# A change to a kernel

A Trainium2 kernel in raw Bass. Each change is traced through the code before it is run; then its result is given, and at the end why.

## The inputs

From the reference program:

~~~python
D_MODEL = 1024
BATCH = 1
SEQ = 256
DEPTH = 2
GRID_W = 64
CTX_LEN = 256
HEAD_DIM = 64
ROPE_THETA = 10000.0
Q_BLOCK = 128
MLA_HEADS = 8
MLA_Q_RANK = 256
MLA_KV_RANK = 128
MLA_NOPE = 64
MLA_ROPE = 32
MLA_V = 64
SWA_HEADS = 8
SWA_KV_HEADS = 2
SWA_GROUP = SWA_HEADS // SWA_KV_HEADS
WINDOW = 128
DIFF_HEADS = D_MODEL // (2 * HEAD_DIM)
D_FF = 2816
ALPHA = (2 * DEPTH) ** 0.25
BETA = (8 * DEPTH) ** -0.25
LN_EPS = 1e-5
RMS_EPS = 1e-6
NEG_INF = -1e30
N_EVEN = (DEPTH + 1) // 2
N_ODD = DEPTH // 2
EVEN_Q_SIZES = (MLA_Q_RANK, SWA_HEADS * HEAD_DIM)
EVEN_KV_SIZES = (MLA_KV_RANK, MLA_ROPE, SWA_KV_HEADS * HEAD_DIM, SWA_KV_HEADS * HEAD_DIM)
EVEN_Q_COLS = sum(EVEN_Q_SIZES)
EVEN_IN = EVEN_Q_COLS + sum(EVEN_KV_SIZES)
EVEN_OUT = MLA_HEADS * MLA_V + SWA_HEADS * HEAD_DIM
DIFF_QK_COLS = DIFF_HEADS * 2 * HEAD_DIM
ODD_IN = 3 * DIFF_QK_COLS
ODD_OUT = DIFF_HEADS * 2 * HEAD_DIM
DEPTH_2 = 1
D_MIX = 2 * D_MODEL
D_SSD = D_MIX // 2
D_SC = D_MIX - D_SSD
CHUNK = 128
def setup_inputs(seed=0):
    out = dict(first_inputs(seed))
    for name, value in second_inputs(seed + 1).items():
        if name != "x":
            out[name + "_2"] = value
    return out
def setup_inputs(seed=0):
    import zlib
    import numpy as np
    out = dict(_drawn_inputs(seed))
    spreads = {}
    factors = {'b_mod': 4.126,
     'ffn_conv_b': 6.977,
     'mla_q_norm': 8.0,
     'mla_w_qb': 3.184,
     'mla_kv_norm': 8.0,
     'swa_sink': 8.0,
     'diff_lam_q1': 3.116,
     'diff_lam_k2': 5.614,
     'diff_subln_g': 35.689,
     'sc_norm_2': 3.288,
     'norm_ffn_2': 2.896,
     'router_group_b_2': 33.216,
     'router_expert_b_2': 3.875,
     'norm_final_2': 22.785}
    for name, (base, spread) in spreads.items():
        noise = np.random.default_rng([zlib.crc32(name.encode()), seed]).standard_normal(out[name].shape)
        drawn = base * np.exp(spread * noise) if base else spread * noise
        out[name] = __import__('jax').numpy.asarray(drawn.astype(out[name].dtype))
    for name, factor in factors.items():
        out[name] = (out[name] * factor).astype(out[name].dtype)
    return out
~~~

## The kernel

This version passes the check below. Parts that the changes do not touch are left out, as marked.

~~~python
import math
from contextlib import ExitStack
import numpy as np
import concourse.bass as bass
from concourse import mybir
F32 = mybir.dt.float32
F32R = mybir.dt.float32r
ALU = mybir.AluOpType
ACT = mybir.ActivationFunctionType
AX = mybir.AxisListType
D = 1024
F = 2816
NF = F // 128
S = 256
NT = 272
TOFF = [0, 16, 144]
TLEN = [16, 128, 128]
NE = 16
ALPHA = 4.0 ** 0.25
LAM_INIT = 0.8 - 0.6 * math.exp(-0.3)
NEG = -1e30
SLOTS = 3
SLOT = 2048
SPLITS = 3
ARENA = 16800
HALF = NF // 2
CAP = 128
def vec_layout():
    at, n = {}, 0
    for name, cols in (
            ("bmod0", 48), ("bmod1", 48),
            ("ln1g0", 8), ("ln1b0", 8), ("ln2g0", 8), ("ln2b0", 8),
            ("ln1g1", 8), ("ln1b1", 8), ("ln2g1", 8), ("ln2b1", 8),
            ("cw0", 66), ("cw1", 66), ("cb0", 22), ("cb1", 22),
            ("qnorm", 2), ("kvnorm", 1), ("subln", 1),
            ("nmix", 8), ("scw", 64), ("scb", 16), ("dskip", 8), ("ssdn", 8),
            ("shw", 24), ("shn", 8), ("nffn", 8), ("nfin", 8),
            ("dtb", 16), ("alog", 16), ("rb", 20), ("sink", 8), ("lam", 256),
            ("cond", 16), ("rw", 160), ("wdt", 128)):
        at[name] = (n, cols)
        n += cols
    return at, n
def const_layout():
    at, n = {}, 0
    for name, cols in (
            ("ident", 128), ("o1024", 128), ("o256", 128), ("o128", 128), ("blk64", 128),
            ("ones", 128), ("tri", 128), ("sfx", 128), ("r128", 128), ("r96", 128),
            ("maska", 128), ("maskb", 128),
            ("cos128", 256), ("sin128", 256), ("cos96", 256), ("sin96", 256),
            ("rank", 4), ("eps5", 1), ("eps6", 1), ("sel4", 2), ("slot", 128)):
        at[name] = (n, cols)
        n += cols
    return at, n
def rope_table(dim):
    row = np.repeat(np.arange(S // 64), 64).astype(np.float32)
    col = np.tile(np.arange(64), S // 64).astype(np.float32)
# ... lines 57 to 63 left out
def rope_perm(dim):
    q = dim // 4
    r = np.zeros((dim, dim), np.float32)
    for i in range(q):
        for b in (0, 2 * q):
            r[b + q + i, b + i] = -1.0
            r[b + i, b + q + i] = 1.0
    return r
def consts():
    at, n = const_layout()
    c = np.zeros((128, n), np.float32)
    def put(name, v):
        o, k = at[name]
        c[:v.shape[0], o:o + v.shape[1]] = v
    i = np.arange(128)
    put("ident", np.eye(128, dtype=np.float32))
    put("o1024", np.full((128, 128), 1 / 1024, np.float32))
    put("o256", np.full((128, 128), 1 / 256, np.float32))
    put("o128", np.full((128, 128), 1 / 128, np.float32))
    put("blk64", (i[:, None] // 64 == i[None, :] // 64).astype(np.float32) / 64)
    put("ones", np.ones((128, 128), np.float32))
    put("tri", (i[:, None] <= i[None, :]).astype(np.float32))
    put("sfx", (i[:, None] > i[None, :]).astype(np.float32))
    r128 = np.zeros((128, 128), np.float32)
    r128[:64, :64] = r128[64:, 64:] = rope_perm(64)
    put("r128", r128)
    r96 = np.zeros((128, 128), np.float32)
    r96[64:96, 64:96] = rope_perm(32)
    put("r96", r96)
    put("maska", np.where(i[None, :] <= i[:, None], 0, NEG).astype(np.float32))
    put("maskb", np.where(i[None, :] >= i[:, None], 0, NEG).astype(np.float32))
    c64, s64 = rope_table(64)
    put("cos128", np.concatenate([c64, c64]))
    put("sin128", np.concatenate([s64, s64]))
    c32, s32 = rope_table(32)
    put("cos96", np.concatenate([np.ones((64, S), np.float32), c32]))
    put("sin96", np.concatenate([np.zeros((64, S), np.float32), s32]))
    put("rank", np.tile(np.array([[4, 3, 2, 1]], np.float32), (128, 1)))
    put("sel4", np.array([[1, 0], [0, 1], [1, 0], [0, 1]], np.float32))
    put("slot", np.tile(np.where(i < CAP, i + 1, 0).astype(np.float32), (128, 1)))
    put("eps5", np.full((128, 1), 1e-5, np.float32))
    put("eps6", np.full((128, 1), 1e-6, np.float32))
    return c
QPERM = [h + 4 * k for h in range(4) for k in range(2)]
RAW = ("qb", "kvb")
def chunk_plan():
    p = [(("mod", 0, i), 2048) for i in range(8)]
    p += [(("abin", 0), 2048), (("abin", 1), 2048), (("abin", 2), 2048), (("abin", 3), 8 * 160), (("abin", 4), 2048)]
    p += [(("kvb", 0), 768)]
    for half in range(2):
        p += [(("qb", half), 768)] + [(("kvb", 1), 256)] * half
        p += [(("mod", 0, i), 2048) for i in range(8 + 8 * half, 16 + 8 * half)]
    p += [(("about", i), 2048) for i in range(4)]
    p += ffn_plan(0)
    p += [(("din", (4 + i) % 12), 2048) for i in range(12)]
    p += [(("dout", i), 2048) for i in range(4)]
    p += ffn_plan(1)
    p += [(("win", i), 2048) for i in range(24)]
    p += [(("wout", half, i), 2048) for half in (1, 0) for i in range(4)]
    for e in range(NE + 1):
        if e < NE:
            p += [((kind, e, i), 2048) for kind in ("eg", "eu") for i in range(2)]
        if e:
            p += [(("ed", e - 1, i), 2048) for i in range(2)]
    return p
def ffn_plan(l):
    p = []
    for half in range(2):
# ... lines 132 to 139 left out
def pack_k(w):
    k, m = w.shape
    return w.reshape(k // 128, 128, m).transpose(1, 0, 2).reshape(128, -1)
def host_chunk(x, key):
    kind = key[0]
    if kind == "mod":
        i, half = divmod(key[2], 2)
# ... lines 147 to 166 left out
        l, half, j = key[1:]
# ... lines 168 to 173 left out
    if kind == "win":
        w = x["w_in_2"][0]
        bch = w[:, 3088:].reshape(D, 3, 8, 128).transpose(0, 2, 1, 3).reshape(D, 3072)
        i = key[1]
        return pack_k(w[:, 256 * i:256 * i + 256] if i < 12 else bch[:, 256 * (i - 12):256 * (i - 12) + 256])
    if kind == "wout":
        half, i = key[1:]
        return pack_k(x["w_out_2"][0][1024 * half:1024 * half + 1024, 256 * i:256 * i + 256])
    if kind in ("eg", "eu"):
        w = x["expert_w_gate_2" if kind == "eg" else "expert_w_up_2"][0, key[1]]
        return pack_k(w[512 * key[2]:512 * key[2] + 512])
    if kind == "ed":
        return pack_k(x["expert_w_down_2"][0, key[1]][256 * key[2]:256 * key[2] + 256])
def host_vec(x):
    at, n = vec_layout()
    v = np.zeros((128, n), np.float32)
    def cols(a):
        return np.asarray(a).reshape(-1, 128).T
    def put(name, a):
        o, k = at[name]
        v[:, o:o + k] = a
    for l in range(2):
        put(f"bmod{l}", cols(x["b_mod"][l]))
        for nm in ("ln1", "ln2"):
            put(f"{nm}g{l}", cols(x[f"{nm}_g"][l]))
            put(f"{nm}b{l}", cols(x[f"{nm}_b"][l]))
        put(f"cw{l}", cols(x["ffn_conv_w"][l]))
        put(f"cb{l}", cols(x["ffn_conv_b"][l]))
    put("qnorm", cols(x["mla_q_norm"][0]))
    put("kvnorm", cols(x["mla_kv_norm"][0]))
    put("subln", cols(x["diff_subln_g"][0]))
    put("nmix", cols(x["norm_mix_2"][0]))
    put("scw", cols(x["ssd_conv_w_2"][0]))
    put("scb", cols(x["ssd_conv_b_2"][0]))
    put("dskip", cols(np.repeat(x["D_skip_2"][0], 64)))
    put("ssdn", cols(x["ssd_norm_2"][0]))
    put("shw", cols(x["sc_conv_w_2"][0]))
    put("shn", cols(x["sc_norm_2"][0]))
    put("nffn", cols(x["norm_ffn_2"][0]))
    put("nfin", cols(x["norm_final_2"]))
    put("dtb", x["dt_bias_2"][0][None])
    put("alog", x["A_log_2"][0][None])
    put("rb", np.concatenate([x["router_group_b_2"][0], x["router_expert_b_2"][0]])[None])
    put("sink", x["swa_sink"][0][None])
    put("lam", np.concatenate([x["diff_lam_q1"][0], x["diff_lam_k1"][0],
                               x["diff_lam_q2"][0], x["diff_lam_k2"][0]])[None])
    put("cond", np.stack([cols(x["c"][0]), cols(x["c_ctx"])], -1).reshape(128, 16))
    put("rw", pack_k(np.concatenate([x["router_group_w_2"][0], x["router_expert_w_2"][0]], 1)))
    put("wdt", pack_k(x["w_in_2"][0][:, 3072:3088]))
    return v
class Queue:
    def __init__(self, sem):
        self.sem, self.n, self.items, self.seen = sem, 0, [], {}
    def wait(self, *toks):
        for t in toks:
            if t is not None and self.seen.get(t[0].name, 0) < t[1]:
                self.seen[t[0].name] = t[1]
                self.items.append((None, t))
    def do(self, fn, *toks, sig=True):
        self.wait(*toks)
        if sig:
            self.n += 1
        self.items.append((fn, sig))
        return (self.sem, self.n) if sig else None
    @property
    def last(self):
        return (self.sem, self.n) if self.n else None
    def emit(self, eng, first=0, end=None):
        for fn, a in self.items[first:end]:
            if fn is None:
                eng.wait_ge(a[0], a[1])
            else:
                ins = fn(eng)
                if a:
                    ins.then_inc(self.sem, 1)
def build(nc, wts, xin, meta, vecs, csts, out):
    vat, nv = vec_layout()
    cat, ncst = const_layout()
    plan = chunk_plan()
    with ExitStack() as ctx:
        sb = lambda name, shape: ctx.enter_context(nc.sbuf_tensor(name, shape, F32))
        sem = lambda name: ctx.enter_context(nc.semaphore(name))
        ring = sb("ring", [128, SLOTS * SLOT])
        X = sb("X", [128, 8, 512])
        XF = X.rearrange("p a b -> p (a b)")
        HH, HL = (ctx.enter_context(nc.sbuf_tensor(n, [128, 16 * NT], F32R)) for n in ("HH", "HL"))
        WH, WL = (ctx.enter_context(nc.sbuf_tensor(n, [128, SPLITS * SLOT], F32R)) for n in ("WH", "WL"))
        csr = ctx.enter_context(nc.sbuf_tensor("csr", [128, 8, 4], F32R))
        base = nc.sbuf_base
        arena = sb("arena", [128, ARENA])
        PARTS = nc.alloc_sbuf_tensor_at("parts", [128, 2 * HALF * 512], F32R, offset=base)
        vec = sb("vec", [128, nv])
        cst = sb("cst", [128, ncst])
        modv = [sb(f"modv{l}", [128, 48, 2]) for l in range(2)]
        scond = sb("scond", [128, 8, 2])
        mrow = sb("mrow", [4, 512])
        fold = sb("fold", [128, 8, 8])
        lnc = sb("lnc", [128, 4, 8])
        small = sb("small", [128, 256])
        MT = sb("MT", [128, 128])
        flag = ctx.enter_context(nc.sbuf_tensor("flag", [128, 1], mybir.dt.int32))
        ps = ctx.enter_context(nc.psum_tensor("ps", [128, 8, 512], F32))
        pe, act, dve, pool = (Queue(sem(n)) for n in ("s_pe", "s_act", "s_dve", "s_pool"))
        s_w = [sem(f"s_w{i}") for i in range(SLOTS)]
        s_v, s_c, s_x, s_m, s_out = (sem(n) for n in ("s_v", "s_c", "s_x", "s_m", "s_out"))
        VEC, CST, XIN, META = (s_v, 16), (s_c, 16), (s_x, 16), (s_m, 16)
        def V(name, i=0, n=1):
            return vec[:, vat[name][0] + i:vat[name][0] + i + n]
        def C(name, n=None):
            return cst[:, cat[name][0]:cat[name][0] + (n or cat[name][1])]
        ident = C("ident")
        EPS5, EPS6 = C("eps5"), C("eps6")
# ... lines 286 to 288 left out
        def take(keep=False):
            while bank_at[0] % 8 in kept:
                bank_at[0] += 1
            b = bank_at[0] % 8
            bank_at[0] += 1
            if keep:
                kept.add(b)
            pe.wait(bank_free[b])
            return b
        def free(b, tok):
            kept.discard(b)
            bank_free[b] = tok
# ... lines 301 to 306 left out
        def landed(n):
            return (s_w[n % SLOTS], 16 * (n // SLOTS + 1))
        def raw(n):
            a = (n % SLOTS) * SLOT
            return ring[:, a:a + plan[n][1]]
# ... lines 312 to 321 left out
        def chunk(*key):
            n = chunk_at[0]
            assert plan[n][0] == key, (plan[n], key)
            chunk_at[0] += 1
            for i in range(n, min(n + SPLITS, len(plan))):
                if i not in split_of and plan[i][0][0] not in RAW:
                    q = split_at[0] - SPLITS
                    if q < 0 or q in split_free:
                        split_chunk(i)
            if key[0] in RAW:
                pe.wait(landed(n))
                return raw(n)
            pe.wait(split_tok[n])
            return split_of[n][1:]
        def chunk_done():
            n = chunk_at[0] - 1
            if plan[n][0][0] in RAW:
                slot_free[n] = pe.last
            else:
                split_free[split_of[n][0]] = pe.last
        def mm(o, lhsT, rhs, start, stop, *toks, sig=False):
            return pe.do(lambda e: e.matmul(o, lhsT, rhs, start=start, stop=stop), *toks, sig=sig)
        def mm3(o, w, cols, x, k, nk, *toks, sig=False):
            mm(o, w[0][:, cols], x[0], k == 0, False, *toks)
            mm(o, w[0][:, cols], x[1], False, False)
            return mm(o, w[1][:, cols], x[0], False, k == nk - 1, sig=sig)
        def tr(o, i, idn, *toks, sig=False):
            return pe.do(lambda e: e.transpose(o, i, idn), *toks, sig=sig)
        def A(o, i, f, *toks, **kw):
            return act.do(lambda e: e.activation(o, i, f, **kw), *toks)
        def TT(o, a, b, op, *toks):
            return dve.do(lambda e: e.tensor_tensor(o, a, b, op), *toks)
        def TS(o, a, s1, s2, op0, op1, *toks):
            if s2 is None:
                return dve.do(lambda e: e.tensor_scalar(o, a, s1, None, op0), *toks)
            return dve.do(lambda e: e.tensor_scalar(o, a, s1, s2, op0, op1), *toks)
        def STT(o, a, s, b, op0, op1, *toks):
            return dve.do(lambda e: e.scalar_tensor_tensor(out=o, in0=a, scalar=s, in1=b, op0=op0, op1=op1), *toks)
        def CP(o, a, *toks):
            return dve.do(lambda e: e.tensor_copy(o, a), *toks)
        def RMAX(o, a, *toks):
            return dve.do(lambda e: e.tensor_reduce(o, a, AX.X, ALU.max), *toks)
        def RECIP(o, a, *toks):
            return dve.do(lambda e: e.reciprocal(o, a), *toks)
        def split(dst, src, *toks):
            t = A(dst[0], src, ACT.Copy, *toks)
            return TT(dst[1], src, dst[0].bitcast(F32), ALU.subtract, t, *toks)
        def parts(n, width):
            h = lambda t, a: t[:, a:a + n * width].rearrange("p (a b) -> p a b", a=n)
            return h(HH, 0), h(HL, 0)
        def at(p, k, *cols):
            return tuple(t[(slice(None), k) + (cols or (slice(None),))] for t in p)
        top = [0]
        def area(*shape):
            n = int(np.prod(shape))
            a = arena[:, top[0]:top[0] + n]
            top[0] += n
            assert top[0] <= ARENA, top[0]
            if len(shape) == 1:
                return a
            if len(shape) == 2:
                return a.rearrange("p (a b) -> p a b", a=shape[0])
            return a.rearrange("p (a b c) -> p a b c", a=shape[0], b=shape[1])
        def new_phase():
            top[0] = 0
            now = [pe.last, act.last, dve.last, pool.last]
            for q in (pe, act, dve, pool):
                q.wait(*now)
        pe.wait(VEC, CST)
        act.wait(VEC, CST)
        dve.wait(VEC, CST)
        t_cond = A(scond.rearrange("p a b -> p (a b)"), V("cond", 0, 16), ACT.Silu)
        t_cond = A(csr[:, :, 0:2], scond[:, :, :], ACT.Copy, t_cond)
        t_cond = TT(csr[:, :, 2:4], scond[:, :, :], csr[:, :, 0:2].bitcast(F32), ALU.subtract, t_cond)
        mod_tok = {}
        mod_bank = [None]
        row_free = [None]
        def mod_chunk(l, i):
            i, half = divmod(i, 2)
            w = chunk("mod", l, 2 * i + half)
            if half == 0:
                mod_bank[0] = take(keep=True)
            b = mod_bank[0]
            for k in range(4):
                for p in range(2):
                    t = mm(ps[0:4, b, :], csr[:, 4 * half + k, :], w[p][:, 512 * k:512 * k + 512],
                           half == k == p == 0, half == 1 and k == 3 and p == 1, t_cond, sig=(k == 3 and p == 1))
            chunk_done()
            if half == 0:
                return
            t = A(mrow[:, :], ps[0:4, b, :], ACT.Copy, t, row_free[0])
            free(b, t)
            b = take()
            for m in range(4):
                t = mm(ps[:, b, 2 * m:2 * m + 2], mrow[0:4, 128 * m:128 * m + 128], C("sel4")[0:4, :], True, True, t,
                       sig=(m == 3))
            row_free[0] = t
            bm = V(f"bmod{l}", 4 * i, 4).unsqueeze(2).to_broadcast([128, 4, 2])
            o = modv[l][:, 4 * i:4 * i + 4, :]
            t = TT(o, ps[:, b, 0:8].rearrange("p (m s) -> p m s", s=2), bm, ALU.add, t)
            free(b, t)
            if i in (2, 3, 8, 9):
                t = TS(o, o, 1.0, None, ALU.add, None, t)
            mod_tok[l, i // 2] = t
        def halves(n):
            return ((0, 0, 256), (1, 256, 512)) if n == 512 else ((0, 0, 256),)
        def fold_mod(l, sc, sh, gname, bname, lg):
            t = None
            for s in range(2):
                TT(fold[:, s, :], V(f"{gname}{lg}", 0, 8), modv[l][:, sc:sc + 8, s], ALU.mult, mod_tok[l, sc // 8])
                t = TT(fold[:, 4 + s, :], V(f"{bname}{lg}", 0, 8), modv[l][:, sc:sc + 8, s], ALU.mult)
                t = TT(fold[:, 2 + s, :], fold[:, 4 + s, :], modv[l][:, sh:sh + 8, s], ALU.add, t, mod_tok[l, sh // 8])
            TS(lnc[:, 0, :], V(f"{gname}{lg}", 0, 8), ALPHA, None, ALU.mult, None)
            return TS(lnc[:, 1, :], V(f"{bname}{lg}", 0, 8), ALPHA, None, ALU.mult, None)
        def layer_norm(y, ytok, bm, mtok, n, hout, xout, gtok, lat_only=False):
            SQ, T8, U8 = area(3, n), area(8, n), area(3, n)
            RS, SD = area(n), area(n)
            sqf, uf = [None] * 3, [None] * 3
            bv = take(keep=True)
            for j in range(8):
                c = TT(y[:, j, :], y[:, j, :], ps[:, bm, 0:n], ALU.subtract, mtok)
                q = A(SQ[:, j % 3, :], y[:, j, :], ACT.Square, c, sqf[j % 3])
                v = mm(ps[:, bv, 0:n], C("o1024"), SQ[:, j % 3, :], j == 0, j == 7, q, sig=True)
                sqf[j % 3] = v
            free(bm, c)
            s = A(SD, ps[:, bv, 0:n], ACT.Sqrt, v, bias=EPS5, scale=1.0)
            free(bv, s)
            r = RECIP(RS, SD, s)
            htok, xtok = [], []
            if hout is None:
                for j in range(8):
                    t = STT(T8[:, j, :], y[:, j, :], V("ln2g1", j), RS, ALU.mult, ALU.mult, r)
                    xtok.append(A(xout[:, j, 16:NT], T8[:, j, :], ACT.Identity, t, bias=V("ln2b1", j), scale=1.0))
                return None, xtok
            for j in range(8):
                for s, a, e in halves(n):
                    t = STT(T8[:, j, a:e], y[:, j, a:e], fold[:, s, j:j + 1], RS[:, a:e], ALU.mult, ALU.mult, r, gtok)
                for s, a, e in halves(n):
                    t = A(hout[0][:, j, a:e], T8[:, j, a:e], ACT.Identity, t, bias=fold[:, 2 + s, j:j + 1], scale=1.0)
                for s, a, e in halves(n):
                    h = STT(hout[1][:, j, a:e], T8[:, j, a:e], fold[:, 2 + s, j:j + 1],
                            hout[0][:, j, a:e].bitcast(F32), ALU.add, ALU.subtract, t)
                htok.append(h)
            nx = 256 if lat_only else n
            pool.wait(r, htok[7])
            for j in range(8):
                u = U8[:, j % 3, 0:nx]
                t = pool.do(lambda e, u=u, j=j: e.tensor_tensor(u, y[:, j, 0:nx], RS[:, 0:nx], ALU.mult), uf[j % 3])
                uf[j % 3] = A(y[:, j, 0:nx], u, ACT.Identity, t, gtok, scale=lnc[:, 0, j:j + 1], bias=lnc[:, 1, j:j + 1])
                xtok.append(uf[j % 3])
            return htok, xtok
        def out_proj(key, nk, src, stok, n, mt_per, l, gt, nxt, mean=True):
            ytok = []
            bm = take(keep=True) if mean else None
            def mean_of(j):
                return mm(ps[:, bm, 0:n], C("o1024"), X[:, j, 0:n], j == 0, j == 7, ytok[j], sig=(j == 7))
            for i in range(8 // mt_per):
                w = chunk(*key, i)
                c = nk and (w[0].shape[1] // nk)
                for m in range(mt_per):
                    j = i * mt_per + m
                    b = take()
                    for k in range(nk):
                        t = mm3(ps[:, b, 0:n], w, slice(c * k + 128 * m, c * k + 128 * m + 128), at(src, k, slice(0, n)),
                                k, nk, stok[k], sig=(k == nk - 1))
                    for s, a, e in halves(n):
                        y = STT(X[:, j, a:e], ps[:, b, a:e], modv[l][:, gt + j, s:s + 1], X[:, j, a:e],
                                ALU.mult, ALU.add, t, mod_tok[l, gt // 8], nxt[j])
                    free(b, y)
                    ytok.append(y)
                    if mean and j:
                        mean_of(j - 1)
                chunk_done()
            t = mean_of(7) if mean else None
            return ytok, bm, t
        def ffn(l, htok, xtok, n):
            new_phase()
            area(2 * HALF * 512)
            h2 = lambda a: PARTS[:, a * HALF * 512:a * HALF * 512 + HALF * n].rearrange("p (a b) -> p a b", a=HALF)
            H2 = (h2(0), h2(1))
            H = parts(8, n)
            T = area(3, n)
            SG = area(3, n)
            tfree = [None] * 3
            sfree = [None] * 3
            nh = n // 256
            for half in range(2):
                stok = []
                down = pe.last if half else None
                for i in range(HALF):
                    f = HALF * half + i
                    z = f % 3
                    w = chunk("gu", l, f)
                    bg, bu = take(), take()
                    for k in range(8):
                        tg = mm3(ps[:, bg, 0:n], w, slice(256 * k, 256 * k + 128), at(H, k), k, 8, htok[k], sig=(k == 7))
                    for k in range(8):
                        tu = mm3(ps[:, bu, 0:n], w, slice(256 * k + 128, 256 * k + 256), at(H, k), k, 8, sig=(k == 7))
                    chunk_done()
                    cw = lambda a: V(f"cw{l}", 22 * a + f, 1)
                    g3 = ps[:, bg, 0:n].rearrange("p (s t) -> p s t", s=nh)
                    t3 = T[:, z, :].rearrange("p (s t) -> p s t", s=nh)
                    t = A(T[:, z, :], ps[:, bg, 0:n], ACT.Identity, tg, tfree[z], scale=cw(1), bias=V(f"cb{l}", f))
                    t = STT(t3[:, :, 1:256], g3[:, :, 0:255], cw(0), t3[:, :, 1:256], ALU.mult, ALU.add, t)
                    t = STT(t3[:, :, 0:255], g3[:, :, 1:256], cw(2), t3[:, :, 0:255], ALU.mult, ALU.add, t)
                    free(bg, t)
                    t = A(SG[:, z, :], T[:, z, :], ACT.Silu, t, sfree[z])
                    tfree[z] = t
                    t = TT(SG[:, z, :], SG[:, z, :], ps[:, bu, 0:n], ALU.mult, t, tu)
                    free(bu, t)
                    t = split(at(H2, i), SG[:, z, :], t, down)
                    sfree[z] = t
                    stok.append(t)
                    if l == 0:
                        mod_chunk(1, f)
                if l == 0 and half:
                    mod_chunk(1, 22)
                    mod_chunk(1, 23)
                ytok, bm, mt = out_proj(("down", l, half), HALF, H2, stok, n, 1, l, 40, xtok, half == 1)
                xtok = ytok
            return ytok, bm, mt
        def steps(jobs, stages):
            depth = len(stages)
            state = [None] * len(jobs)
            for i in range(len(jobs) + depth - 1):
                for d, st in enumerate(stages):
                    j = i - d
                    if 0 <= j < len(jobs):
                        state[j] = st(j, jobs[j], state[j])
                yield i
        def run_jobs(jobs, stages):
            for _ in steps(jobs, stages):
                pass
        act.wait(XIN)
        dve.wait(XIN)
        for i in range(8):
            mod_chunk(0, i)
        HP = parts(8, 512)
        QS = area(4, 512)
        KS = area(512)
        KV = area(512)
        KR = area(512)
        QN = area(2, 512)
        QM = area(4, 512)
        KM = area(4, 512)
        VM = area(4, 512)
        VS = area(4, 128)
        TMP = area(2, 512)
        early = top[0]
        QA = area(2, 512)
        SQ = area(2, 512)
        RS = area(512)
        HT = area(3, 512)
        top[0] = early
        P = area(2, 2, 512)
        PT = area(2, 4, 256)
        htok, t_ax, ht_free = [], [], [None] * 3
# ... lines 579 to 586 left out
        def proj(w, c0, m, n=512):
            b = take()
            c = w[0].shape[1] // 8
            for k in range(8):
                t = mm3(ps[0:m, b, 0:n], w, slice(c * k + c0, c * k + c0 + m), at(HP, k, slice(0, n)), k, 8, htok[k],
                        sig=(k == 7))
            return b, t
        def keep_proj(dst, w, c0, m, n=512):
            b, t = proj(w, c0, m, n)
            t = A(dst, ps[0:m, b, 0:n], ACT.Copy, t)
            free(b, t)
            return t
# ... lines 599 to 612 left out
        def rms_low(src, toks, n, ones, gname, dst):
# ... lines 614 to 619 left out
            r = RECIP(RS[:, :], RS[:, :], s)
            act.wait(r)
            r = [STT(dst(m), src(m), V(gname, m), RS[:, :], ALU.mult, ALU.mult, r) for m in range(n)]
            act.wait(r[-1])
            return r
        w = chunk("abin", 0)
# ... lines 626 to 659 left out
        def mla_keys(w, i, h):
            b = take()
            t = mm(ps[0:64, b, :], w[:, 64 * i:64 * i + 64], KV[:, :], True, True, kv_tok[0], sig=True)
            km_tok[h % 4] = A(KM[0:64, h % 4, :], ps[0:64, b, :], ACT.Copy, t)
            free(b, km_tok[h % 4])
# ... lines 665 to 685 left out
        for m in range(4):
            qs_tok[m] = rope(QS[:, m, :], 128, "r128", "cos128", "sin128", qs_tok[m])
        act.wait(o_after)
        dve.wait(o_after)
        OP = HP
        mx, nm, sm, rv, es = (small[:, 16 * a:16 * a + 16] for a in range(5))
# ... lines 692 to 755 left out
        def att_pv(j, job, et):
# ... lines 757 to 772 left out
            if second:
                q0 = 0 if lat else 256
                hi, lo = at(OP, ot, slice(q0, q0 + 256))
                e = A(hi, ps[:, b, 0:256], ACT.Copy, t)
                e = TT(lo, ps[:, b, 0:256], hi.bitcast(F32), ALU.subtract, e)
                free(b, e)
                o_tok[ot] = e
            if j % 2 == 1 and mod_left:
                mod_chunk(0, mod_left.pop(0))
            return None
        stages = [att_scores, att_trans, att_pv]
        pairs = lambda h: [x for lat in (1, 0) for x in (("mla", h, lat), ("mla", h + 1, lat))]
        mod_left = list(range(8, 16))
        run_jobs(pairs(0) + pairs(2), stages)
        while mod_left:
            mod_chunk(0, mod_left.pop(0))
        w = chunk("qb", 1)
        act.wait(pe.last)
        dve.wait(pe.last)
        for h in range(4, 8):
            mla_queries(w, h - 4, h)
        chunk_done()
        w = chunk("kvb", 1)
        for h in range(4, 8):
            mla_keys(w, h - 4, h)
        chunk_done()
        mod_left = list(range(16, 24))
        run_jobs(pairs(4) + pairs(6) + [("swa", h, lat) for m in range(4) for lat in (1, 0) for h in (m, m + 4)], stages)
        while mod_left:
            mod_chunk(0, mod_left.pop(0))
        ytok, bm, mt = out_proj(("about",), 8, OP, o_tok, 512, 2, 0, 16, t_ax)
        t_f = fold_mod(0, 32, 24, "ln1g", "ln1b", 0)
        new_phase()
        htok, xtok = layer_norm(X, ytok, bm, mt, 512, parts(8, 512), None, t_f)
        ytok, bm, mt = ffn(0, htok, xtok, 512)
        t_f = fold_mod(1, 8, 0, "ln2g", "ln2b", 0)
        new_phase()
        htok, xtok = layer_norm(X, ytok, bm, mt, 512, parts(8, 512), None, t_f, lat_only=True)
        new_phase()
        Kd = area(8, 512)
        Vd = area(4, 1024)
        Qd = X[:, :, 256:512]
        TMP = area(2, 512)
        tmp_free = [None, None]
        P = area(2, 2, 512)
        PA = area(2, 2, 512)
        PT = area(2, 4, 256)
# ... lines 820 to 863 left out
        t_lam = TS(lm[:, 5:6], lm[:, 4:5], -LAM_INIT, None, ALU.add, None, tl)
        act.wait(o_after)
        dve.wait(o_after)
        OD = parts(8, 256)
        p_free = [None, None]
# ... lines 869 to 928 left out
        SQD = PA.rearrange("p a b c -> p (a b c)")
        RSD = P.rearrange("p a b c -> p (a b c)")
        act.wait(pe.last, dve.last)
        sq = [A(SQD[:, 256 * h:256 * h + 256], Qd[:, h, :], ACT.Square, od_tok[h]) for h in range(8)]
        rs = []
        for a in range(4):
            b = take()
            t = mm(ps[:, b, :], C("o128"), SQD[:, 512 * a:512 * a + 512], True, True, sq[2 * a + 1], sig=True)
            s = A(RSD[:, 512 * a:512 * a + 512], ps[:, b, :], ACT.Sqrt, t, bias=EPS6, scale=1.0)
            free(b, s)
            rs.append(s)
        for a in range(4):
            r = RECIP(RSD[:, 512 * a:512 * a + 512], RSD[:, 512 * a:512 * a + 512], rs[a])
            for h in (2 * a, 2 * a + 1):
                t = STT(Qd[:, h, :], Qd[:, h, :], sg, RSD[:, 256 * h:256 * h + 256], ALU.mult, ALU.mult, r, t_sg)
                od_tok[h] = split(at(OD, h), Qd[:, h, :], t)
        ytok, bm, mt = out_proj(("dout",), 8, OD, od_tok, 256, 2, 1, 16, xtok)
        t_f = fold_mod(1, 32, 24, "ln1g", "ln1b", 1)
        new_phase()
        XL = X[:, :, 0:256]
        R = XF[:, 0:8 * NT].rearrange("p (a b) -> p a b", a=8)
        htok, xtok = layer_norm(XL, ytok, bm, mt, 256, parts(8, 256), None, t_f)
        ytok, bm, mt = ffn(1, htok, xtok, 256)
        new_phase()
        _, xtok = layer_norm(XL, ytok, bm, mt, 256, None, R, None)
        act.wait(META)
        for j in range(8):
            t = A(R[:, j, 0:16], MT[:, 16 * j:16 * j + 16], ACT.Copy, xtok[-1])
        rtok = [t] * 8
        YP = parts(16, NT)
# ... lines 959 to 968 left out
        ZS = area(8, NT)
        XC = area(16, NT)
        YC = area(8, NT)
        XD = area(3, 1024)
        CBm = area(4, 656)
        EE = area(2, 656)
# ... lines 975 to 977 left out
        CV = spare[:, 0:816].rearrange("p (a b) -> p a b", a=3)
        CG = spare[:, 816:1360].rearrange("p (a b) -> p a b", a=2)
        SG2 = spare[:, 1360:1648].rearrange("p (a b) -> p a b", a=2)
        YS = XC[:, 8:16, :]
        UF = XD.rearrange("p a b -> p (a b)")[:, 0:8 * NT].rearrange("p (a b) -> p a b", a=8)
# ... lines 983 to 1007 left out
        def win_tile(w, m):
            b = take()
            for k in range(8):
                t = mm3(ps[:, b, 0:NT], w, slice(256 * k + 128 * m, 256 * k + 128 * m + 128), at(YP, k), k, 8, utok[k],
                        sig=(k == 7))
            return b, t
# ... lines 1014 to 1067 left out
        def dAc(c):
            return dA[0:TLEN[c], 16 * c:16 * c + 16]
# ... lines 1070 to 1172 left out
        sc_norm(7)
        act.wait(win_end)
        dve.wait(win_end)
        def wout_half(half, i, toks):
            w = chunk("wout", half, i)
            for m in range(2):
# ... lines 1179 to 1186 left out
        for _ in heads:
            pass
        SQ2, RS2 = XC, EE
        act.wait(pe.last, dve.last)
        sq = [A(SQ2[:, x, :], YS[:, x, :], ACT.Square, ys_tok[x]) for x in range(8)]
        wout_half(1, 0, yc_tok)
# ... lines 1193 to 1213 left out
        UT = tuple(PARTS[:, a:a + 3072].rearrange("p (c f) -> p c f", c=3) for a in (0, 3072))
        P = PARTS[:, 6144:7680].rearrange("p (c s) -> p c s", c=3)
        PT = PARTS[:, 7680:7680 + 4 * NT].rearrange("p (g t) -> p g t", g=4)
        Y = PARTS[:, 8768:9792], PARTS[:, 9792:10816]
        HT = tuple(PARTS[:, a:a + 1024].rearrange("p (z s) -> p z s", z=2) for a in (0, 1024))
        XG = parts(8, 512)
        UF = area(8, NT)
        RSTD = area(NT)
        SG = area(2, 512)
        CNT = area(16)
        CW = area(16)
# ... lines 1225 to 1238 left out
        def over(a, n=4):
            return a.unsqueeze(2).to_broadcast([128, 3, n])
        def first_max(src, m, h, tok):
            t = RMAX(m, src, tok)
            t = TT(h, src, over(m), ALU.is_equal, t)
            t = TT(h, h, C("rank").unsqueeze(1).to_broadcast([128, 3, 4]), ALU.mult, t)
            t = RMAX(col[:, 7, :], h, t)
            return TT(h, h, over(col[:, 7, :]), ALU.is_equal, t)
# ... lines 1247 to 1324 left out
        PF = P.bitcast(F32)
# ... lines 1326 to 1334 left out
        def slots_by_token(g):
            b = take()
            for c in range(3):
                o, n = TOFF[c], TLEN[c]
                t = tr(ps[:, b, o:o + n], PF[0:n, c, 128 * g:128 * g + 128], ident[0:n, 0:n], sig=(c == 2))
            t = A(PT[:, g, :], ps[:, b, 0:NT], ACT.Copy, t)
            free(b, t)
            pt_tok.append(t)
# ... lines 1343 to 1424 left out
        for q in spill:
            q.wait(*entry)
        G = arena[:, 0:4 * NT].rearrange("p (a b) -> p a b", a=4)
        CB = arena[:, 4 * NT:5 * NT]
        SB = arena[:, 5 * NT:5 * NT + 12]
# ... lines 1430 to 1441 left out
        def two_chunks(*key):
            over_loads.append((key, [pe.last] if over_loads else entry))
            pe.wait((s_over, 32 * len(over_loads)))
        def dense_in(kind, e, m):
            b = take()
            for k in range(8):
                t = mm(ps[:, b, 0:NT], ring[:, 512 * k + 128 * m:512 * k + 128 * m + 128], UF[:, k, :], k == 0, k == 7,
                       sig=(k == 7))
            return b, t
# ... lines 1451 to 1480 left out
        for q in spill:
            q.wait(*[o.last for o in spill])
        pe, act, dve = main
        cut = [len(q.items) for q in main]
# ... lines 1485 to 1487 left out
        RSTD = area(NT)
        OUT = area(8, NT)
# ... lines 1490 to 1493 left out
        def over_capacity(e, name):
            r = e.alloc_register("over_" + name)
            e.wait_ge(*flag_tok)
            e.reg_load(r, flag[0:1, 0:1])
            return e.If_ne(r, 0)
        def emit_all(e, i, name):
            main[i].emit(e, 0, cut[i])
            with over_capacity(e, name):
                spill[i].emit(e)
            main[i].emit(e, cut[i])
        @block.sync
        def _(sp):
            for n, (key, c) in enumerate(plan):
                if n >= SLOTS:
                    sp.wait_ge(*slot_free[n - SLOTS])
                s = n % SLOTS
                src = wts[int(offs[n]):int(offs[n + 1])].rearrange("(p c) -> p c", p=128)
                sp.dma_start(ring[:, s * SLOT:s * SLOT + c], src).then_inc(s_w[s], 16)
            with over_capacity(sp, "sp"):
                for n, (key, done) in enumerate(over_loads):
                    for t in done:
                        sp.wait_ge(*t)
                    for i in range(2):
                        m = index[key + (i,)]
                        src = wts[int(offs[m]):int(offs[m + 1])].rearrange("(p c) -> p c", p=128)
                        sp.dma_start(ring[:, i * SLOT:i * SLOT + SLOT], src).then_inc(s_over, 16)
                for q in spill:
                    sp.wait_ge(*q.last)
            for h in range(2):
                sp.wait_ge(*otok[4 * h + 3])
                sp.dma_start(out.rearrange("p (j t) -> p j t", j=8)[:, 4 * h:4 * h + 4, :],
                             OUT[:, 4 * h:4 * h + 4, 16:NT]).then_inc(s_out, 16)
            sp.wait_ge(s_out, 32)
        @block.gpsimd
        def _(e):
            e.dma_start(MT[:, :], meta).then_inc(s_m, 16)
            pool.emit(e)
        @block.scalar
        def _(e):
            e.dma_start(vec[:, :], vecs).then_inc(s_v, 16)
            e.dma_start(cst[:, :], csts).then_inc(s_c, 16)
            e.dma_start(X.rearrange("p a b -> p (a b)"), xin).then_inc(s_x, 16)
            emit_all(e, 1, "act")
        @block.vector
        def _(e):
            emit_all(e, 2, "dve")
        @block.tensor
        def _(e):
            emit_all(e, 0, "pe")
def kernel(**inputs):
    import concourse.bacc as bacc
    from concourse.bass_utils import run_bass_kernel_spmd as run
    x = {k: np.asarray(v) for k, v in inputs.items()}
    nc = bacc.Bacc("TRN2", target_bir_lowering=False, num_devices=1)
    fmajor = lambda a: a.T.reshape(8, 128, -1).transpose(1, 0, 2)
    xin = np.concatenate([fmajor(x["x"][0]), fmajor(x["ctx"][0])], -1).reshape(128, -1)
    arrays = {
        "wts": np.concatenate([host_chunk(x, k).reshape(-1) for k, _ in chunk_plan()]),
        "xin": xin,
        "meta": fmajor(x["meta_tokens_2"]).reshape(128, -1),
        "vecs": host_vec(x),
        "csts": consts(),
    }
    arrays = {k: np.ascontiguousarray(v) for k, v in arrays.items()}
    args = [nc.dram_tensor(k, v.shape, F32, kind="ExternalInput").ap() for k, v in arrays.items()]
    out = nc.dram_tensor("out", (128, 2048), F32, kind="ExternalOutput").ap()
    build(nc, *args, out)
    r = run(nc, [arrays], core_ids=[0])
    got = np.asarray(r.results[0]["out"]).reshape(128, 8, 256)
    return np.ascontiguousarray(got.transpose(2, 1, 0).reshape(1, 256, 1024))
~~~

## The check

Each version is built for the chip and then run in the instruction-level simulator with its race detector on. The run must end, and the outputs must be finite and agree with the reference within bounds. A version can fail by a data race, a semaphore race, a deadlock, NaN or inf, wrong values, a read of memory that it has not written, or a refusal by the build. The simulator fills memory that was never written with NaN and refuses most reads of bytes that still belong to an earlier tile.

## Change 1, to the kernel above

~~~diff
--- before.py
+++ after.py
@@ -36,7 +36,7 @@
             ("nmix", 8), ("scw", 64), ("scb", 16), ("dskip", 8), ("ssdn", 8),
             ("shw", 24), ("shn", 8), ("nffn", 8), ("nfin", 8),
             ("dtb", 16), ("alog", 16), ("rb", 20), ("sink", 8), ("lam", 256),
-            ("cond", 16), ("rw", 160), ("wdt", 128)):
+            ("rw", 160), ("wdt", 128)):
         at[name] = (n, cols)
         n += cols
     return at, n
@@ -184,11 +184,12 @@
         return pack_k(w[512 * key[2]:512 * key[2] + 512])
     if kind == "ed":
         return pack_k(x["expert_w_down_2"][0, key[1]][256 * key[2]:256 * key[2] + 256])
+def host_cols(a):
+    return np.asarray(a).reshape(-1, 128).T
 def host_vec(x):
     at, n = vec_layout()
     v = np.zeros((128, n), np.float32)
-    def cols(a):
-        return np.asarray(a).reshape(-1, 128).T
+    cols = host_cols
     def put(name, a):
         o, k = at[name]
         v[:, o:o + k] = a
@@ -217,7 +218,6 @@
     put("sink", x["swa_sink"][0][None])
     put("lam", np.concatenate([x["diff_lam_q1"][0], x["diff_lam_k1"][0],
                                x["diff_lam_q2"][0], x["diff_lam_k2"][0]])[None])
-    put("cond", np.stack([cols(x["c"][0]), cols(x["c_ctx"])], -1).reshape(128, 16))
     put("rw", pack_k(np.concatenate([x["router_group_w_2"][0], x["router_expert_w_2"][0]], 1)))
     put("wdt", pack_k(x["w_in_2"][0][:, 3072:3088]))
     return v
@@ -246,7 +246,7 @@
                 ins = fn(eng)
                 if a:
                     ins.then_inc(self.sem, 1)
-def build(nc, wts, xin, meta, vecs, csts, out):
+def build(nc, wts, xin, meta, vecs, conds, csts, out):
     vat, nv = vec_layout()
     cat, ncst = const_layout()
     plan = chunk_plan()
@@ -271,11 +271,12 @@
         lnc = sb("lnc", [128, 4, 8])
         small = sb("small", [128, 256])
         MT = sb("MT", [128, 128])
+        cond = sb("cond", [128, 16])
         flag = ctx.enter_context(nc.sbuf_tensor("flag", [128, 1], mybir.dt.int32))
         ps = ctx.enter_context(nc.psum_tensor("ps", [128, 8, 512], F32))
         pe, act, dve, pool = (Queue(sem(n)) for n in ("s_pe", "s_act", "s_dve", "s_pool"))
         s_w = [sem(f"s_w{i}") for i in range(SLOTS)]
-        s_v, s_c, s_x, s_m, s_out = (sem(n) for n in ("s_v", "s_c", "s_x", "s_m", "s_out"))
+        s_v, s_c, s_x, s_m, s_cd, s_out = (sem(n) for n in ("s_v", "s_c", "s_x", "s_m", "s_cd", "s_out"))
         VEC, CST, XIN, META = (s_v, 16), (s_c, 16), (s_x, 16), (s_m, 16)
         def V(name, i=0, n=1):
             return vec[:, vat[name][0] + i:vat[name][0] + i + n]
@@ -385,12 +386,9 @@
         def new_phase():
             top[0] = 0
             now = [pe.last, act.last, dve.last, pool.last]
-            for q in (pe, act, dve, pool):
+            for q in (act, dve, pool):
                 q.wait(*now)
-        pe.wait(VEC, CST)
-        act.wait(VEC, CST)
-        dve.wait(VEC, CST)
-        t_cond = A(scond.rearrange("p a b -> p (a b)"), V("cond", 0, 16), ACT.Silu)
+        t_cond = A(scond.rearrange("p a b -> p (a b)"), cond[:, :], ACT.Silu, (s_cd, 16))
         t_cond = A(csr[:, :, 0:2], scond[:, :, :], ACT.Copy, t_cond)
         t_cond = TT(csr[:, :, 2:4], scond[:, :, :], csr[:, :, 0:2].bitcast(F32), ALU.subtract, t_cond)
         mod_tok = {}
@@ -407,10 +405,18 @@
                     t = mm(ps[0:4, b, :], csr[:, 4 * half + k, :], w[p][:, 512 * k:512 * k + 512],
                            half == k == p == 0, half == 1 and k == 3 and p == 1, t_cond, sig=(k == 3 and p == 1))
             chunk_done()
-            if half == 0:
+            mod_finish()
+            if half:
+                t = A(mrow[:, :], ps[0:4, b, :], ACT.Copy, t, row_free[0])
+                free(b, t)
+                mod_left_over.append((l, i, t))
+        mod_left_over = []
+        def mod_finish():
+            if not mod_left_over:
                 return
-            t = A(mrow[:, :], ps[0:4, b, :], ACT.Copy, t, row_free[0])
-            free(b, t)
+            l, i, t = mod_left_over.pop()
+            for q in (pe, act, dve):
+                q.wait(VEC, CST)
             b = take()
             for m in range(4):
                 t = mm(ps[:, b, 2 * m:2 * m + 2], mrow[0:4, 128 * m:128 * m + 128], C("sel4")[0:4, :], True, True, t,
@@ -434,9 +440,9 @@
             TS(lnc[:, 0, :], V(f"{gname}{lg}", 0, 8), ALPHA, None, ALU.mult, None)
             return TS(lnc[:, 1, :], V(f"{bname}{lg}", 0, 8), ALPHA, None, ALU.mult, None)
         def layer_norm(y, ytok, bm, mtok, n, hout, xout, gtok, lat_only=False):
-            SQ, T8, U8 = area(3, n), area(8, n), area(3, n)
+            SQ, T8, HB = area(3, n), area(8, n), area(3, n)
             RS, SD = area(n), area(n)
-            sqf, uf = [None] * 3, [None] * 3
+            sqf = [None] * 3
             bv = take(keep=True)
             for j in range(8):
                 c = TT(y[:, j, :], y[:, j, :], ps[:, bm, 0:n], ALU.subtract, mtok)
@@ -453,22 +459,25 @@
                     t = STT(T8[:, j, :], y[:, j, :], V("ln2g1", j), RS, ALU.mult, ALU.mult, r)
                     xtok.append(A(xout[:, j, 16:NT], T8[:, j, :], ACT.Identity, t, bias=V("ln2b1", j), scale=1.0))
                 return None, xtok
+            hb_free = [None] * 3
+            htok = [None] * 8
+            nt = [None] * 8
+            for j in range(9):
+                if j < 8:
+                    nt[j] = TT(T8[:, j, :], y[:, j, :], RS, ALU.mult, r)
+                    for s, a, e in halves(n):
+                        t = A(HB[:, j % 3, a:e], T8[:, j, a:e], ACT.Identity, nt[j], gtok, hb_free[j % 3],
+                              scale=fold[:, s, j:j + 1], bias=fold[:, 2 + s, j:j + 1])
+                    hi = A(hout[0][:, j, :], HB[:, j % 3, :], ACT.Copy, t)
+                if j:
+                    i = j - 1
+                    htok[i] = TT(hout[1][:, i, :], HB[:, i % 3, :], hout[0][:, i, :].bitcast(F32), ALU.subtract, hi_tok)
+                    hb_free[i % 3] = htok[i]
+                hi_tok = hi
+            nx = 256 if lat_only else n
             for j in range(8):
-                for s, a, e in halves(n):
-                    t = STT(T8[:, j, a:e], y[:, j, a:e], fold[:, s, j:j + 1], RS[:, a:e], ALU.mult, ALU.mult, r, gtok)
-                for s, a, e in halves(n):
-                    t = A(hout[0][:, j, a:e], T8[:, j, a:e], ACT.Identity, t, bias=fold[:, 2 + s, j:j + 1], scale=1.0)
-                for s, a, e in halves(n):
-                    h = STT(hout[1][:, j, a:e], T8[:, j, a:e], fold[:, 2 + s, j:j + 1],
-                            hout[0][:, j, a:e].bitcast(F32), ALU.add, ALU.subtract, t)
-                htok.append(h)
-            nx = 256 if lat_only else n
-            pool.wait(r, htok[7])
-            for j in range(8):
-                u = U8[:, j % 3, 0:nx]
-                t = pool.do(lambda e, u=u, j=j: e.tensor_tensor(u, y[:, j, 0:nx], RS[:, 0:nx], ALU.mult), uf[j % 3])
-                uf[j % 3] = A(y[:, j, 0:nx], u, ACT.Identity, t, gtok, scale=lnc[:, 0, j:j + 1], bias=lnc[:, 1, j:j + 1])
-                xtok.append(uf[j % 3])
+                xtok.append(A(y[:, j, 0:nx], T8[:, j, 0:nx], ACT.Identity, gtok, scale=lnc[:, 0, j:j + 1],
+                              bias=lnc[:, 1, j:j + 1]))
             return htok, xtok
         def out_proj(key, nk, src, stok, n, mt_per, l, gt, nxt, mean=True):
             ytok = []
@@ -494,8 +503,16 @@
                 chunk_done()
             t = mean_of(7) if mean else None
             return ytok, bm, t
-        def ffn(l, htok, xtok, n):
-            new_phase()
+        def two_tiles(o0, o1, w, x, toks, by_k):
+            order = [(m, k) for k in range(8) for m in range(2)] if by_k else [(m, k) for m in range(2) for k in range(8)]
+            done = [None, None]
+            for m, k in order:
+                t = mm3((o0, o1)[m], w, slice(256 * k + 128 * m, 256 * k + 128 * m + 128), at(x, k), k, 8, toks[k], sig=(k == 7))
+                done[m] = t or done[m]
+            return done
+        def ffn(l, htok, xtok, n, fold_next=None):
+            top[0] = 0
+            t_f = None
             area(2 * HALF * 512)
             h2 = lambda a: PARTS[:, a * HALF * 512:a * HALF * 512 + HALF * n].rearrange("p (a b) -> p a b", a=HALF)
             H2 = (h2(0), h2(1))
@@ -507,16 +524,13 @@
             nh = n // 256
             for half in range(2):
                 stok = []
-                down = pe.last if half else None
+                down = pe.last if half else xtok[7]
                 for i in range(HALF):
                     f = HALF * half + i
                     z = f % 3
                     w = chunk("gu", l, f)
                     bg, bu = take(), take()
-                    for k in range(8):
-                        tg = mm3(ps[:, bg, 0:n], w, slice(256 * k, 256 * k + 128), at(H, k), k, 8, htok[k], sig=(k == 7))
-                    for k in range(8):
-                        tu = mm3(ps[:, bu, 0:n], w, slice(256 * k + 128, 256 * k + 256), at(H, k), k, 8, sig=(k == 7))
+                    tg, tu = two_tiles(ps[:, bg, 0:n], ps[:, bu, 0:n], w, H, htok, f == 0)
                     chunk_done()
                     cw = lambda a: V(f"cw{l}", 22 * a + f, 1)
                     g3 = ps[:, bg, 0:n].rearrange("p (s t) -> p s t", s=nh)
@@ -537,9 +551,13 @@
                 if l == 0 and half:
                     mod_chunk(1, 22)
                     mod_chunk(1, 23)
+                    mod_finish()
+                if half and fold_next:
+                    dve.wait(*htok)
+                    t_f = fold_mod(*fold_next)
                 ytok, bm, mt = out_proj(("down", l, half), HALF, H2, stok, n, 1, l, 40, xtok, half == 1)
                 xtok = ytok
-            return ytok, bm, mt
+            return ytok, bm, mt, t_f
         def steps(jobs, stages):
             depth = len(stages)
             state = [None] * len(jobs)
@@ -552,10 +570,11 @@
         def run_jobs(jobs, stages):
             for _ in steps(jobs, stages):
                 pass
+        for i in range(8):
+            mod_chunk(0, i)
+        mod_finish()
         act.wait(XIN)
         dve.wait(XIN)
-        for i in range(8):
-            mod_chunk(0, i)
         HP = parts(8, 512)
         QS = area(4, 512)
         KS = area(512)
@@ -786,6 +805,7 @@
         run_jobs(pairs(0) + pairs(2), stages)
         while mod_left:
             mod_chunk(0, mod_left.pop(0))
+        mod_finish()
         w = chunk("qb", 1)
         act.wait(pe.last)
         dve.wait(pe.last)
@@ -800,12 +820,12 @@
         run_jobs(pairs(4) + pairs(6) + [("swa", h, lat) for m in range(4) for lat in (1, 0) for h in (m, m + 4)], stages)
         while mod_left:
             mod_chunk(0, mod_left.pop(0))
+        mod_finish()
+        t_f = fold_mod(0, 32, 24, "ln1g", "ln1b", 0)
         ytok, bm, mt = out_proj(("about",), 8, OP, o_tok, 512, 2, 0, 16, t_ax)
-        t_f = fold_mod(0, 32, 24, "ln1g", "ln1b", 0)
         new_phase()
         htok, xtok = layer_norm(X, ytok, bm, mt, 512, parts(8, 512), None, t_f)
-        ytok, bm, mt = ffn(0, htok, xtok, 512)
-        t_f = fold_mod(1, 8, 0, "ln2g", "ln2b", 0)
+        ytok, bm, mt, t_f = ffn(0, htok, xtok, 512, (1, 8, 0, "ln2g", "ln2b", 0))
         new_phase()
         htok, xtok = layer_norm(X, ytok, bm, mt, 512, parts(8, 512), None, t_f, lat_only=True)
         new_phase()
@@ -942,13 +962,14 @@
             for h in (2 * a, 2 * a + 1):
                 t = STT(Qd[:, h, :], Qd[:, h, :], sg, RSD[:, 256 * h:256 * h + 256], ALU.mult, ALU.mult, r, t_sg)
                 od_tok[h] = split(at(OD, h), Qd[:, h, :], t)
+        dve.wait(*htok)
+        t_f = fold_mod(1, 32, 24, "ln1g", "ln1b", 1)
         ytok, bm, mt = out_proj(("dout",), 8, OD, od_tok, 256, 2, 1, 16, xtok)
-        t_f = fold_mod(1, 32, 24, "ln1g", "ln1b", 1)
         new_phase()
         XL = X[:, :, 0:256]
         R = XF[:, 0:8 * NT].rearrange("p (a b) -> p a b", a=8)
         htok, xtok = layer_norm(XL, ytok, bm, mt, 256, parts(8, 256), None, t_f)
-        ytok, bm, mt = ffn(1, htok, xtok, 256)
+        ytok, bm, mt, _ = ffn(1, htok, xtok, 256)
         new_phase()
         _, xtok = layer_norm(XL, ytok, bm, mt, 256, None, R, None)
         act.wait(META)
@@ -1509,6 +1530,11 @@
                 s = n % SLOTS
                 src = wts[int(offs[n]):int(offs[n + 1])].rearrange("(p c) -> p c", p=128)
                 sp.dma_start(ring[:, s * SLOT:s * SLOT + c], src).then_inc(s_w[s], 16)
+                if n == 1:
+                    sp.dma_start(vec[:, :], vecs).then_inc(s_v, 16)
+                    sp.dma_start(cst[:, :], csts).then_inc(s_c, 16)
+                if n == 5:
+                    sp.dma_start(X.rearrange("p a b -> p (a b)"), xin).then_inc(s_x, 16)
             with over_capacity(sp, "sp"):
                 for n, (key, done) in enumerate(over_loads):
                     for t in done:
@@ -1530,9 +1556,7 @@
             pool.emit(e)
         @block.scalar
         def _(e):
-            e.dma_start(vec[:, :], vecs).then_inc(s_v, 16)
-            e.dma_start(cst[:, :], csts).then_inc(s_c, 16)
-            e.dma_start(X.rearrange("p a b -> p (a b)"), xin).then_inc(s_x, 16)
+            e.dma_start(cond[:, :], conds).then_inc(s_cd, 16)
             emit_all(e, 1, "act")
         @block.vector
         def _(e):
@@ -1552,6 +1576,7 @@
         "xin": xin,
         "meta": fmajor(x["meta_tokens_2"]).reshape(128, -1),
         "vecs": host_vec(x),
+        "conds": np.stack([host_cols(x["c"][0]), host_cols(x["c_ctx"])], -1).reshape(128, 16),
         "csts": consts(),
     }
     arrays = {k: np.ascontiguousarray(v) for k, v in arrays.items()}
~~~

### Trace

**1. Hunks in order.**
- vec_layout, host_vec: `cond` (16 columns) leaves `vec`; `host_cols` becomes a module function.
- build signature: `conds` is added; new tensor `cond` [128,16] and semaphore `s_cd`.
- new_phase: `pe` no longer waits. The up-front VEC/CST waits of pe, act and dve go; Silu reads `cond` after `(s_cd, 16)`.
- mod_chunk: its tail is deferred to `mod_finish`, which carries the VEC/CST waits.
- layer_norm: T8 holds y*RS, HB replaces U8, and the Pool loop is gone.
- two_tiles; ffn loses new_phase, `down` starts at `xtok[7]`, and fold_mod moves inside.
- The 8 mod chunks now precede the XIN waits; fold_mod precedes out_proj for "about" and "dout".
- SP issues vec and cst after n=1 and X after n=5; ACT issues only cond. The host passes `conds`.

**2. Names, arguments, space.** The dict order wts, xin, meta, vecs, conds, csts matches the parameters. Since the total is near the limit, in bytes: ring 24576, X 16384, HH+HL 34816, WH+WL 49152, csr 128, arena 67200, cst 10784, modv 768, scond 64, mrow 2048, fold 256, lnc 128, small 1024, MT 512, flag 4. The old vec is 1112 columns, 4448 bytes; the sum is 212292 of about 212992. The new vec is 4384 and cond 64, so the total does not move.

**3. Can the reordered loads deadlock?** SP waits only from n=3, on `slot_free[0]`; vec and cst are issued before that. `chunk` for mod 0 requests splits of 0, 1, 2, and those need only landed data as far as printed (split_chunk is left out). The first mod_finish that pops runs in chunk 2, and its VEC wait is met by the n=1 issue. The X load follows n=5, which needs `slot_free[2]`, produced by the split requested at chunk 0. ACT and DVE wait on XIN only after chunk 7. No cycle appears.

**4. Is a constant read before its load?** Before the first pop, PE reads csr (after `t_cond`) and the split weights. Apart from the splits, ACT reads cond, scond and `ps`; DVE reads scond and csr. The sel4 and bmod reads follow `q.wait(VEC, CST)`. All three queues pass that line before layer_norm, projections or attention, so o1024, ident and EPS5 are covered as well.

**5. mod_chunk by hand.** Chunk 0: keep bank 0, matmuls, nothing to pop. Chunk 1: the same bank is finished, ACT copies to mrow, bank freed, (0,0,t) appended. Chunk 2: keep bank 1, matmuls, pop, take bank 2, four selector matmuls waiting on t, `row_free` set. Chunk 3: the mrow write waits on that `row_free`. A middle pair, chunks 10 and 11 of layer 1, straddles the first down projection: chunk 10 keeps its bank, pops i=4, and out_proj skips the kept bank. Last, chunk 23 appends i=11 and the explicit `mod_finish()` empties it before `mod_tok[1,5]` could be needed. For layer 0, chunk 7 plus finish gives `mod_tok[0,0]` and `[0,1]`, ahead of HP.

**6. Does the shifted take() clobber a held bank?** A half-0 call now takes two banks and a half-1 call none. In ffn, bg and bu are freed before mod_chunk. In att_pv the call sits after an odd job, once `second` has freed its bank in the printed lines. att_scores, att_trans and part of att_pv are left out, so banks held there across stages cannot be counted; nothing printed shows one.

**7. layer_norm.** j=0: DVE writes T8[0] after r (r follows every c on DVE, so y is complete); ACT writes HB[0] after nt[0] and gtok, then the hi copy waits on t, the later of the halves. j=1: htok[0] uses `hi_tok`, still the hi of j=0, because the assignment comes at the loop's end. j=3: HB slot 0 waits `hb_free[0]` = htok[0], set at j=1. j=8: only htok[7], after hi of 7. The formula y*RS*fold[s]+fold[2+s] is unchanged. The xtok operations read T8[j]; ACT has already waited on nt[7], which also covers overwriting y[j]. For lat_only, only columns 0:256 are written while T8 is full width, as hout needs.

**8. ffn without new_phase.** At n=512: SQ 0–1536, T8 1536–5632, HB 5632–7168, RS 7168–7680, SD 7680–8192. H2 hi is 0–5632 and lo 5632–11264; T starts at 11264, SG at 12800. T and SG touch nothing live. H2 hi overlaps SQ and T8: SQ's PE reads were awaited by Sqrt, and T8's last read is xtok[7], passed to split as `down`. H2 lo overlaps HB, RS and SD. HB's DVE reads end at htok[7], which PE awaits before tg, ACT awaits tg, and DVE awaits ACT; RS and SD readers precede it. At n=256 everything old ends at 4096 and hi ends at 2816, below HB, so the same tokens serve.

**9. PE without new_phase.** PE writes only PSUM, and each take waits `bank_free`. Its SBUF reads need producers: SQ has q, H has htok[k], H2 has stok[k], the mean has ytok[j]. Writers still wait `pe.last`, and mean_of(7) signals, so HH, HL and the arena are not overwritten early. Could a PE read in later phases have leaned on the removed wait? Much of the diff, SSD and router code is left out; several of the printed ones carry tokens (`utok[k]`, `sq[2 * a + 1]`, `yc_tok`).

**10. two_tiles.** At f=0 the accumulations alternate between banks bg and bu; `first_mm` clears only its own bank, as the Trainium skill's PSUM page says, so neither disturbs the other. Columns 256k and 256k+128 are the old slices. `t or done[m]` holds each k=7 token; pe.last in chunk_done is tu's.

**11. Earlier fold_mod.** In ffn(0), half 1, DVE overwrites fold and lnc. The readers on ACT are the HB operations (complete by htok) and the lnc reads up to xtok[7]. DVE awaited xtok[7] as `down` in half 0; waiting only htok would not cover lnc, but that earlier wait does. Before "dout", an intervening new_phase made DVE wait on ACT. For "about", `mod_finish()` precedes, so `mod_tok[0,4]` and `[0,3]` exist. Any earlier fold user in the lines left out cannot be checked.

**12. Weighing.** No certain fault is found. The riskiest new access is the H2 write over T8, closed by `down = pe.last if half else xtok[7]`. The remaining doubt is an untokened PE read in later phases, or a bank held across attention stages. The expectation is a clean run with matching values.

Verdict before the run: it passes the check (chance of passing: 83 in 100).

### Result

The version passed the check.

## Why change 1 passed

A near version deadlocked:

~~~text
DeadlockException: Deadlock detected!
simulate(): machine quiescent with 40 timeline(s) still parked — deadlock:
  core 0 I-3273: parked on SemWait { wait: SyncWait { sync_type: semaphore, id: 109, ant_name: Some("s_x"), wait_mode: sem_ge_imm, wait_value: Some(16), wait_reg: None }, receive_overhead_ns: 11 }
  core 0 I-59: parked on SemWait { wait: SyncWait { sync_type: semaphore, id: 102, ant_name: Some("s_dve"), wait_mode: sem_ge_imm, wait_value: Some(2), wait_reg: None }, receive_overhead_ns: 0 }
[cut]
~~~

From that version to this one:

~~~diff
--- before.py
+++ after.py
@@ -571,9 +571,9 @@
             for _ in steps(jobs, stages):
                 pass
-        act.wait(XIN)
-        dve.wait(XIN)
         for i in range(8):
             mod_chunk(0, i)
         mod_finish()
+        act.wait(XIN)
+        dve.wait(XIN)
         HP = parts(8, 512)
         QS = area(4, 512)
~~~

The easiest place to break is the X load. It left the ACT queue, where `xin` was issued before any wait, and now follows `if n == 5` in the SP loop. SP reaches n=5 only through `sp.wait_ge(*slot_free[n - SLOTS])` for slots 0, 1 and 2. Those slots are released by the splits that `chunk` requests inside `mod_chunk(0, 0)`. In this version that loop and `mod_finish()` stand before `act.wait(XIN)` and `dve.wait(XIN)`, so ACT and DVE can do the splits that let SP reach n=5.

The near version differs only in putting both waits before the loop. Its I-3273 is parked on `s_x` >= 16. I-59 is parked on `s_dve` >= 2, likely SP at n=3. DVE's first signal is the `t_cond` subtraction; the second is likely the split of chunk 0, queued behind the X wait. X thus waited for a slot whose release waited for X. The body of `split_chunk` is left out, so the instruction pairing is inferred.

The rule comes from the code: each queue emits its items in order, and an item behind a wait cannot run until that wait is met. The passing kernel had the same two waits ahead of the loop. It was protected there because ACT issued the X load itself, ahead of `emit_all`, without needing a ring slot.

On a chip. No chip run of this version is shown, and a pass in the simulator leaves that open.

The trace in hindsight. Step 3 decided it: SP needs `slot_free[2]`, "produced by the split requested at chunk 0", and "ACT and DVE wait on XIN only after chunk 7". The near run confirms that this order matters. The last step ranked the H2 write over T8 as riskiest instead; that ordering is also closed, by `xtok[7]`.

Step 6 is false in "A half-0 call now takes two banks": with nothing pending it takes one, as at chunk 0 (step 5 says so) and after an explicit `mod_finish()`, at chunks 8 and 16 and layer 1's chunk 0.

Steps 3, 6, 9 and 11 rested partly on left-out lines. The pass settles, for the simulator and on the paths that it ran, the doubts about banks held across attention stages, untokened PE reads and earlier fold users.

To carry over. When a load moves into a queue that is throttled by freed ring slots, check that no engine waits for that load before doing the work that frees the slots in front of it.
